# A change to a kernel

A Trainium2 kernel in raw Bass. Each change is traced through the code before it is run; then its result is given, and at the end why.

## The inputs

From the reference program:

~~~python
D_MODEL = 1024
BATCH = 1
SEQ = 2048
DEPTH = 2
A_EXPAND = 2
A_WIDTH = A_EXPAND * D_MODEL
A_GROUPS = 8
A_GROUP_DIM = A_WIDTH // A_GROUPS
CHUNK = 128
HEAD_DIM = 64
Q_HEADS = D_MODEL // HEAD_DIM
KV_HEADS = 2
Q_PER_KV = Q_HEADS // KV_HEADS
WINDOW = 128
ROPE_THETA = 10000.0
EPS = 1e-6
kernel_name = "yoco_gmlp_swa_sink_hybrid"
_drawn_inputs = setup_inputs
def setup_inputs(seed: int = 0) -> dict:
    key = jax.random.key(seed)
    ks = jax.random.split(key, 24)
    na = DEPTH // 2
    nb = DEPTH - na
    D = D_MODEL
    f32 = jnp.float32
    nrm = lambda k, shape, s: jax.random.normal(k, shape, f32) * s
    x = nrm(ks[0], (BATCH, SEQ, D), 1.0)
    c = nrm(ks[1], (BATCH, D), 1.0)
    positions = jnp.broadcast_to(jnp.arange(SEQ, dtype=jnp.int32)[None, :], (BATCH, SEQ))
    return {
        "x": x,
        "c": c,
        "positions": positions,
        "a_norm": 1.0 + nrm(ks[2], (na, D), 0.02),
        "a_ada_w": nrm(ks[3], (na, D, 3 * D), 0.5 * D ** -0.5),
        "a_ada_b": nrm(ks[4], (na, 3 * D), 0.01),
        "a_w_in": nrm(ks[5], (na, D, 3 * A_WIDTH), D ** -0.5),
        "a_ln_g": 1.0 + nrm(ks[6], (na, A_WIDTH), 0.02),
        "a_ln_b": nrm(ks[7], (na, A_WIDTH), 0.02),
        "a_w_s": nrm(ks[8], (na, A_GROUPS, CHUNK, CHUNK), CHUNK ** -0.5),
        "a_b_s": 1.0 + nrm(ks[9], (na, A_GROUPS, CHUNK), 0.02),
        "a_w_out": nrm(ks[10], (na, A_WIDTH, D), A_WIDTH ** -0.5),
        "kv_norm": 1.0 + nrm(ks[11], (D,), 0.02),
        "w_kv": nrm(ks[12], (D, 2 * KV_HEADS * HEAD_DIM), D ** -0.5),
        "b_norm": 1.0 + nrm(ks[13], (nb, D), 0.02),
        "b_ada_w": nrm(ks[14], (nb, D, 3 * D), 0.5 * D ** -0.5),
        "b_ada_b": nrm(ks[15], (nb, 3 * D), 0.01),
        "b_w_in": nrm(ks[16], (nb, D, 2 * Q_HEADS * HEAD_DIM), D ** -0.5),
        "b_sinks": nrm(ks[17], (nb, Q_HEADS), 0.5),
        "b_w_out": nrm(ks[18], (nb, Q_HEADS * HEAD_DIM, D), (Q_HEADS * HEAD_DIM) ** -0.5),
        "final_norm": 1.0 + nrm(ks[19], (D,), 0.02),
    }
def setup_inputs(seed=0):
    import zlib
    import numpy as np
    out = dict(_drawn_inputs(seed))
    spreads = {}
    factors = {'a_norm': 8.0,
     'a_ada_b': 8.0,
     'a_ln_g': 25.585,
     'a_ln_b': 24.779,
     'a_b_s': 8.0,
     'kv_norm': 25.763,
     'b_norm': 25.378,
     'b_ada_b': 8.0,
     'b_sinks': 64.0,
     'final_norm': 7.924}
    for name, (base, spread) in spreads.items():
        noise = np.random.default_rng([zlib.crc32(name.encode()), seed]).standard_normal(out[name].shape)
        drawn = base * np.exp(spread * noise) if base else spread * noise
        out[name] = __import__('jax').numpy.asarray(drawn.astype(out[name].dtype))
    for name, factor in factors.items():
        out[name] = (out[name] * factor).astype(out[name].dtype)
    return out
~~~

## The kernel

This version passes the check below. Parts that the changes do not touch are left out, as marked.

~~~python
import concourse.bass as bass
from concourse import mybir
from contextlib import ExitStack
F32 = mybir.dt.float32
F32R = mybir.dt.float32r
I32 = mybir.dt.int32
U32 = mybir.dt.uint32
ALU = mybir.AluOpType
ACT = mybir.ActivationFunctionType
AXIS_X = mybir.AxisListType.X
P = 128
D = 1024
SEQ = 2048
WIDTH = 2 * D
KT = D // P
T = 512
NG = SEQ // T
NC = T // P
GROUPS = 8
GD = WIDTH // GROUPS
FT = WIDTH // P
HEAD = 64
HEADS = D // HEAD
KVH = 2
# ... lines 25 to 33 left out
PI_BELOW = 3.1415925
# ... lines 35 to 37 left out
STEPS = 16
# ... lines 39 to 50 stand in the diff
    return kv, block, 4 * (2 * kv + st % 2)
def yoco_kernel(nc, x, c, positions, a_norm, a_ada_w, a_ada_b, a_w_in, a_ln_g, a_ln_b, a_w_s, a_b_s,
# ... lines 53 to 55 left out
    with ctx:
        base = (nc.sbuf_base + 63) // 64 * 64
        ctx.enter_context(nc.sbuf_tensor("arena", [P, (nc.sbuf_bytes_remaining - 256) // 4], F32))
        limit = nc.sbuf_top
        here = [base]
        K = 1024
# ... lines 62 to 65 left out
        def place(name, at, shape, dt):
            return nc.alloc_sbuf_tensor_at(name, [P] + shape, dt, offset=at)
        raw_at, whi_at, late_at = region(16 * K), region(16 * K), region(16 * K)
        h0_at, r1_at, r2_at, vy_at, x1_at = (region(16 * K), region(32 * K), region(32 * K),
                                             region(32 * K), region(16 * K))
        vyh_at = vy_at + 16 * K
# ... lines 72 to 87 left out
        gu = place("gu", gt + 4 * K, [2, T], F32)
        wz = place("wz", gt + 8 * K, [2, T], F32)
# ... lines 90 to 99 stand in the diff
        xt = place("xt", vy_at, [KT, T], F32)
        ob = place("ob", vy_at, [KT, T], F32)
        fn = place("fn", late_at, [D], F32)
        bt = place("bt", late_at + 4 * K, [2, 512], F32)
        hfx = place("hfx", late_at + 8 * K, [2, T], F32)
        junk = place("junk", late_at + 12 * K, [D], F32)
        xn = place("xn", vyh_at, [2, D], F32)
        xs = place("xs", r1_at, [NC, D], F32)
        cs = place("cs", vyh_at, [2, T], F32)
# ... lines 109 to 115 stand in the diff
        dst = place("dst", region(4 * K), [NC, KVH, P], F32R)
        vf = place("vf", region(2560), [5, P], F32)
        wst = place("wst", region(4 * K), [GROUPS, P], F32)
        rs = place("rs", region(4 * K), [GROUPS * P], F32)
        bsh = place("bsh", region(4 * K), [GROUPS * P], F32)
        gate_a = place("gate_a", region(4 * K), [D], F32)
        gate_b = place("gate_b", region(4 * K), [D], F32)
        ident = place("ident", region(512), [P], F32)
        ot_at = region(1024)
        ot = place("ot", ot_at, [2, P], F32)
        ones = place("ones", ot_at, [P], F32)
# ... lines 127 to 137 left out
        sinks, nsinks = small("sinks", HEADS), small("nsinks", HEADS)
        sc = small("sc", KT)
        sct = small("sct", KT)
        ga, sa, gb, sb_ = small("ga", KT), small("sa", KT), small("gb", KT), small("sb", KT)
        lngh, lnbh = small("lngh", FT), small("lnbh", FT)
# ... lines 143 to 145 left out
        ssq1, r1, r1t = small("ssq1", NC), small("r1", NC), small("r1t", NC)
# ... lines 147 to 153 left out
        freq, fexp, fbase, sign = small("freq", 1), small("fexp", 1), small("fbase", 1), small("sign", 1)
        assert used[0] <= small_at + SMALL
        assert here[0] <= limit, (here[0], limit)
        ps = ctx.enter_context(nc.psum_tensor("ps", [P, 4096], F32))
        def bank(b, n=512, at=0):
            return ps[:, 512 * b + at:512 * b + at + n]
        tables = nc.dram_tensor("rope_tables", [NG, P, 2, T], F32).ap()
        per = {}
        def sem(name, per_group=0):
            s = ctx.enter_context(nc.semaphore(name))
            per[name] = per_group
            return s
        def at(name, i, k):
            return per[name] * i + k
        raw_in = [sem(f"raw_in{q}", 16 * (UNITS // 2 + GROUPS)) for q in range(4)]
        kv_in = sem("kv_in", 16)
        x_in, x1_in, fn_in, cs_in = (sem("x_in", 16), sem("x1_in", 16), sem("fn_in", 16), sem("cs_in", 16))
        rows_in, ws_in, bs_in, bc_in = sem("rows_in"), sem("ws_in"), sem("bs_in"), sem("bc_in")
        ada_in = [sem(f"ada_in{r}") for r in range(4)]
        pos_in, tab_out = sem("pos_in"), sem("tab_out")
        y_out = sem("y_out", 64)
        piece_done, kv_full = sem("piece_done", PIECES), sem("kv_full", 4)
        pe_pro, ada_mm = sem("pe_pro"), sem("ada_mm")
        xt_full = sem("xt_full", 8)
        mix_full = sem("mix_full", 16)
        t1_full = sem("t1_full", 8)
# ... lines 180 to 183 left out
        x_sq, h_hi = sem("x_sq", 1), sem("h_hi", 8)
        v_gelu, u_gelu, z_tanh, y_hi = sem("v_gelu", 16), sem("u_gelu", 16), sem("z_tanh", 16), sem("y_hi", 16)
        x1_sq, x1_norm, kvn_hi, kv_copied = (sem("x1_sq", 4), sem("x1_norm", 4), sem("kvn_hi", 8),
                                             sem("kv_copied", 4))
        xt_copied = sem("xt_copied", 8)
        v_hi, d_hi, hb_hi, k_hi, k_dup = (sem("v_hi", 1), sem("d_hi", 1), sem("hb_hi", 8), sem("k_hi", 1),
# ... lines 190 to 193 left out
        sin_done = sem("sin_done")
        w_lo, kv_scaled, kv_split = sem("w_lo", 2 * UNITS), sem("kv_scaled", 1), sem("kv_split", 1)
        pool_pro, pool_mask = sem("pool_pro"), sem("pool_mask")
# ... lines 197 to 203 stand in the diff
        x1_ready, kvn_lo = sem("x1_ready", 4), sem("kvn_lo", 8)
        shifted, d_f, vd_lo, hb_f, hb_lo = (sem("shifted", 1), sem("d_f", 1), sem("vd_lo", 1), sem("hb_f", 8),
                                            sem("hb_lo", 8))
        rope_read, roped, k_lo, q_lo = sem("rope_read", 9), sem("roped", 9), sem("k_lo", 1), sem("q_lo", 8)
        m_ready, r_ready, o_done = sem("m_ready", 16), sem("r_ready", 16), sem("o_done", 16)
# ... lines 209 to 215 stand in the diff
            with eng.Fori(1, NG) as i:
# ... lines 217 to 229 left out
        def h_tile(kt, hl):
            return h_low[:, kt, hl, :] if kt < 4 else h_high[:, kt - 4, hl, :]
        @block.sync
        def _(sp):
# ... lines 234 to 265 left out
            def group(i):
                first = isinstance(i, int)
                def v_slab(j):
                    for ku in range(2):
                        if isinstance(j, int) and j == 0:
                            continue
                        unit(i, U_V // 2 + j, ku,
                             lambda kt: [wa[:, 4 * ku + kt:4 * ku + kt + 2, bass.ds(WIDTH + 512 * j, 512)]])
# ... lines 274 to 287 stand in the diff
                    .then_inc(x1_in, 16)
# ... lines 289 to 299 left out
                sp.wait_ge(piece_done, pieces(i, U_UZ + 15, 8))
                sp.dma_start(kv_raw[:], wkv).then_inc(kv_in, 16)
                with sp.Fori(1, 4) as k:
                    a_out_units(k)
                def b_units(s, after_last):
                    for ku in range(2):
                        unit(i, U_Q // 2 + s, ku,
                             lambda kt: [wb[:, 4 * ku + kt:4 * ku + kt + 2, bass.ds(512 * s, 512)]], after_last=after_last)
                b_units(0, True)
                sp.wait_ge(t1_full, at("t1_full", i, 8))
                if first:
                    sp.wait_ge(tab_out, 16 * NG)
                sp.dma_start(cs[:], tables[bass.ds(i, 1)].rearrange("o p a t -> (o p) a t")).then_inc(cs_in, 16)
                with sp.Fori(1, 4) as s:
                    b_units(s, False)
                for k in range(2):
# ... lines 316 to 342 left out
        def _(pool):
# ... lines 344 to 376 left out
            def lo(i, half, p, halves=(0, 1)):
                for hh in halves:
                    rows_ = slice(2 * hh, 2 * hh + 2)
                    pool.wait_ge(w_hi, at("w_hi", i, 2 * (2 * half + p) + hh + 1))
                    g.tensor_tensor(wlo[p][:, rows_], raw[p][:, rows_], whi[p][:, rows_].bitcast(F32),
                                    ALU.subtract).then_inc(w_lo, 1)
# ... lines 383 to 393 left out
            def group(i):
# ... lines 395 to 421 left out
                for st in range(STEPS + 2):
                    if st >= 2:
# ... lines 424 to 427 left out
                        g.tensor_tensor(pt[:, k % 2, 2:4].rearrange("p a (h q) -> p (a h) q", h=4),
                                        pt[:, k % 2, 0:2].bitcast(F32).rearrange("p a (h q) -> p (a h) q", h=4),
                                        keep[:, None, :].broadcast_to([P, 8, P]), ALU.mult).then_inc(pt_masked, 1)
                    if st < STEPS:
                        pool.wait_ge(r_ready, at("r_ready", i, st + 1))
# ... lines 433 to 447 stand in the diff
                    lo(i + 1, 0, 1)
# ... lines 449 to 458 left out
        def _(act):
# ... lines 460 to 474 left out
            def hi(i, half, p, extra=0, halves=(0, 1)):
                for hh in halves:
                    rows_ = slice(2 * hh, 2 * hh + 2)
                    arrived = raw_in[2 * p + hh]
                    act.wait_ge(arrived, at(arrived_name(p, hh), i, 16 * (half + 1 + extra)))
                    s.activation(whi[p][:, rows_], raw[p][:, rows_], ACT.Copy).then_inc(w_hi, 1)
# ... lines 481 to 484 left out
            def x_squares(n):
                for cnk in range(NC):
# ... lines 487 to 489 left out
                    last = squares(xs, ssq, cnk)
# ... lines 491 to 503 stand in the diff
                    act.wait_ge(roped, at("roped", i, n - 1))
                for q in range(4):
                    o = 32 * (q ^ 1)
                    last = s.activation(zb[32 * q:32 * q + 32, 2 * (n % 2), :], ps[o:o + 32, 512 * b:512 * b + 512],
                                        ACT.Copy)
                last.then_inc(swapped, 1)
# ... lines 510 to 529 left out
            def group(i):
                first = isinstance(i, int)
                def v_slab(j, extra=0):
                    hi(i, j + 1, 0, extra=extra)
                    for cnk in range(NC):
                        act.wait_ge(piece_done, pieces(i, U_V + 2 * j + 1, 2 * cnk + 2))
                        dst = vy[:, bass.ds(2048 * j, 2048)].rearrange("p (g c n) -> p g c n", g=2, c=NC)
                        s.activation(dst[:, :, cnk, :], bank(4 + cnk).rearrange("p (g n) -> p g n", g=2),
                                     ACT.Gelu_apprx_tanh).then_inc(v_gelu, 1)
                    hi(i, j + 1, 1, extra=extra)
# ... lines 540 to 549 stand in the diff
                    v_slab(3, 1)
                def uz_slab(g, peeled, units=True):
# ... lines 552 to 555 left out
                    for ft in range(2):
                        act.wait_ge(piece_done, pieces(i, U_UZ + 2 * g + 1, 2 * ft + 2))
                        s.activation(gu[:, ft, :], bank(ft), ACT.Gelu_apprx_tanh).then_inc(u_gelu, 1)
                    for ft in range(2):
                        act.wait_ge(piece_done, pieces(i, U_UZ + 2 * g + 1, 2 * ft + 6))
                        s.activation(wz[:, ft, :], bank(2 + ft), ACT.Tanh, scale=0.5).then_inc(z_tanh, 1)
                    if units:
                        hi(i, U_UZ // 2 + 1 + g, 1, extra=g + 2)
                def y_round(ku):
                    if ku == 1:
                        act.wait_ge(piece_done, pieces(i, U_UZ + 15, 8))
                    elif ku >= 2:
                        act.wait_ge(piece_done, pieces(i, U_AO + 2 * ku - 3, 8))
                    for t in range(4):
# ... lines 570 to 575 stand in the diff
                hi(i, 12, 0, extra=8)
# ... lines 577 to 581 left out
                hi(i, 13, 1, extra=8)
# ... lines 583 to 590 stand in the diff
                def x1_squares(cnk):
# ... lines 592 to 603 stand in the diff
                        s.activation(xt[:, 4 * hh:4 * hh + 4, P * cnk:P * cnk + P],
# ... lines 605 to 609 left out
                def copy_kv(cnk):
                    act.wait_ge(kv_full, at("kv_full", i, cnk + 1))
# ... lines 612 to 631 stand in the diff
                    s.activation(hb[:, kt, 0, :], zb[:, kt % 2, :], ACT.Copy).then_inc(hb_hi, 1)
# ... lines 633 to 648 stand in the diff
                s.activation(ks[64:P, 1, 0, P:5 * P], zb[64:P, 1, :], ACT.Copy).then_inc(k_hi, 1)
# ... lines 650 to 655 left out
                    .then_inc(k_dup, 1)
# ... lines 657 to 662 stand in the diff
                for st in range(STEPS + 3):
                    if 2 <= st <= STEPS + 1:
# ... lines 665 to 668 left out
                        s.activation(pt[:, k % 2, 0, :], bank(6), ACT.Copy).then_inc(pt_hi, 1)
# ... lines 670 to 678 left out
                    if st >= 3:
# ... lines 680 to 685 left out
                        s.activation(ot[64:P], low[:, :, 1, :], ACT.Copy).then_inc(o_low, 1)
                    for what, n in Q_AT_STEP.get(st, ()):
                        q_do[what](i, n)
                    for n in Z_AT_STEP.get(st, ()):
# ... lines 690 to 697 stand in the diff
                if first:
                    x_squares(1)
# ... lines 700 to 706 stand in the diff
                    h_round(i + 1)
# ... lines 708 to 722 left out
        def _(dve):
# ... lines 724 to 726 left out
            dve.wait_ge(pe_pro, 1)
            v.tensor_copy(vec[:], bank(0, ROWS)).then_inc(dve_pro, 1)
# ... lines 729 to 731 left out
            dve.wait_ge(act_pro, 1)
# ... lines 733 to 746 stand in the diff
                    dve.drain()
                    dve.wait_ge(ada_in[n % 4], 16 * (n // 4 + 1))
                    if kt == 0:
                        if piece >= 1:
                            dve.wait_ge(ada_mm, piece)
                        v.tensor_scalar(acc[:], adw[:, n % 4, :], sc[:, 0:1], None, ALU.mult) \
                            .then_inc(ada_used, 1)
                    else:
                        v.scalar_tensor_tensor(acc[:], adw[:, n % 4, :], sc[:, kt:kt + 1], acc[:],
                                               ALU.mult, ALU.add).then_inc(ada_used, 1)
# ... lines 757 to 762 left out
            def x_scale(n):
                dve.wait_ge(x_rstd, at("x_rstd", n, 1))
# ... lines 765 to 780 stand in the diff
            ada_sum(0)
            x_scale(0)
# ... lines 783 to 794 stand in the diff
                    dve.drain()
                    v.tensor_scalar(tab[:, 2, :], tab[:, 1, :], MAGIC, None, ALU.add)
                    dve.drain()
                    v.tensor_scalar(tab[:, 1, :], tab[:, 2, :], -MAGIC, None, ALU.add)
                    dve.drain()
                    v.scalar_tensor_tensor(tab[:, 2, :], tab[:, 1, :], -C1, tab[:, 0, :], ALU.mult, ALU.add)
                    dve.drain()
                    v.scalar_tensor_tensor(tab[:, 2, :], tab[:, 1, :], -C2, tab[:, 2, :], ALU.mult, ALU.add)
                    dve.drain()
                    v.scalar_tensor_tensor(tab[:, 2, :], tab[:, 1, :], -C3, tab[:, 2, :], ALU.mult, ALU.add)
# ... lines 805 to 814 stand in the diff
                dve.wait_ge(swapped, at("swapped", i, n + 1))
                v.tensor_tensor(whole, bank(b), cs[:, 0, :], ALU.mult).then_inc(rope_read, 1)
                v.tensor_tensor(other, other, cs[:, 1, :], ALU.mult)
                dve.drain()
                v.tensor_tensor(whole, whole, other, ALU.add).then_inc(roped, 1)
# ... lines 820 to 841 left out
            def group(i):
                first = isinstance(i, int)
# ... lines 844 to 848 left out
                if first:
                    for j in range(4):
# ... lines 851 to 863 stand in the diff
                    dve.wait_ge(piece_done, pieces(i, 0, 0))
                    dve.nop(nofuse=True)
                dve.drain()
                for cnk in range(NC):
                    last = v.bn_aggr(mv[:, cnk, :], stats[:, cnk].rearrange("p j s -> p (j s)"))
                last.then_inc(v_mean, 1)
# ... lines 870 to 902 left out
                def y_rest(ku):
                    dve.drain()
                    for t in range(4 * ku, 4 * ku + 4):
                        dve.wait_ge(y_hi, at("y_hi", i, t + 1))
                        y = y_hl[ku % 2]
                        v.tensor_tensor(y[:, t % 4, 1, :], vy[:, T * t:T * t + T], y[:, t % 4, 0, :].bitcast(F32),
                                        ALU.subtract).then_inc(y_lo, 1)
                uz_group(0, first)
                with dve.Fori(1, GROUPS - 1) as j:
# ... lines 912 to 919 stand in the diff
                    ins = v.tensor_tensor(tmp, bank(4 * n + cnk), gate[:, 512 * n:512 * n + 512], ALU.mult)
# ... lines 921 to 926 left out
                        ins.then_inc(signal, 1)
                dve.wait_ge(x1_in, at("x1_in", i, 16))
                if first:
                    dve.wait_ge(pool_pro, 1)
                v.tensor_copy(ks[:, :, :, 0:P], ks[:, :, :, 4 * P:5 * P].bitcast(F32))
                v.tensor_copy(vst[:, 0], vst[:, 4].bitcast(F32))
                v.tensor_copy(vf[:, 0, :], vf[:, 4, :]).then_inc(shifted, 1)
                def complete(k):
# ... lines 935 to 940 stand in the diff
                        dve.wait_ge(kvn_hi, at("kvn_hi", i, 2 * cnk + hh + 1))
                        v.tensor_tensor(kvn[:, cnk, 4 * hh:4 * hh + 4, 1, :],
# ... lines 943 to 954 stand in the diff
                dve.nop(nofuse=True)
                def hb_whole(kt):
                    dve.drain()
                    v.tensor_scalar(zb[:, kt % 2, :], xt[:, kt, :], gb[:, kt:kt + 1], sb_[:, kt:kt + 1],
                                    ALU.mult, ALU.add).then_inc(hb_f, 1)
                hb_whole(0)
                for kt in range(KT):
                    if kt + 1 < KT:
                        hb_whole(kt + 1)
# ... lines 964 to 978 stand in the diff
# ... lines 979 to 982 left out
                v.tensor_tensor(ks[64:P, 1, 1, P:5 * P], zb[64:P, 1, :], ks[64:P, 1, 0, P:5 * P].bitcast(F32),
                                ALU.subtract).then_inc(k_lo, 1)
                q_in(i, 1)
                q_out(i, 0)
# ... lines 987 to 992 stand in the diff
# ... lines 993 to 1059 left out
                for cnk in range(NC):
                    dve.wait_ge(x2_rstd, at("x2_rstd", i, cnk + 1))
                    v.scalar_tensor_tensor(x1[:, cnk, :], x1[:, cnk, :], r2[:, cnk:cnk + 1], fn[:],
                                           ALU.mult, ALU.mult).then_inc(final, 1)
            groups(dve, group)
        @block.tensor
        def _(pe):
            t_ = nc.tensor
            def split3(dst, stat, mov, start, stop):
                t_.matmul(dst, stat[0], mov[0], start=start, stop=False)
                t_.matmul(dst, stat[0], mov[1], start=False, stop=False)
                return t_.matmul(dst, stat[1], mov[0], start=False, stop=stop)
# ... lines 1072 to 1086 stand in the diff
                    last = t_.matmul(bank(b, 1, col + m), acc[:, P * m:P * m + P], ones[:, 0:1],
                                     start=True, stop=True)
                last.then_inc(ada_mm, 1)
            def ada_rows(piece):
                pe.wait_ge(ada_used, KT * (piece + 1))
                for n in range(2):
                    last = t_.matmul(bank(n), ones[:], acc[:, 512 * n:512 * n + 512], start=True, stop=True)
                last.then_inc(ada_mm, 1)
            def x_transposes(n, kts):
# ... lines 1096 to 1102 stand in the diff
            ada_columns(0, 7, P)
# ... lines 1104 to 1109 stand in the diff
                first = isinstance(i, int)
                def half_pieces(unit, piece, before=None, parity=None, ks=range(8)):
                    for k in ks:
                        j, hh = in_halves(parity, k)
# ... lines 1114 to 1120 left out
                def v_slab(j):
                    for ku in range(2):
# ... lines 1123 to 1130 left out
                        def piece(cnk, k):
                            kt = 4 * ku + k
                            tok = slice(P * cnk, P * cnk + P)
                            return split3(bank(4 + cnk), (h_tile(kt, 0)[:, tok], h_tile(kt, 1)[:, tok]),
                                          (whi[ku][:, k, :], wlo[ku][:, k, :]), kt == 0, kt == KT - 1)
# ... lines 1136 to 1142 stand in the diff
                        if j < 3:
                            ada_columns(2 + j, 2, KT * (j - 1))
                        else:
                            pe.wait_ge(dve_pro, 3)
                            ada_rows(5)
                    pe.wait_ge(dve_pro, 4)
# ... lines 1149 to 1249 left out
                def filler(f):
                    unit = U_Q + 2 + f // 8
                    ku = unit % 2
                    def bank_read(j):
                        if unit == 34:
                            q_read(j)
                        elif unit == 36:
                            q_read(4 + j)
                        elif unit == 38:
                            pe.wait_ge(zb_used, at("zb_used", i, 1 + j))
                    half_pieces(unit, feature_piece(ku, hb_of), bank_read, ku, (f % 8,))
# ... lines 1261 to 1280 left out
                def values(k):
                    kv, blk, h0 = step_of(k)
                    if k == 0:
                        pe.wait_ge(vd_lo, at("vd_lo", i, 1))
# ... lines 1285 to 1289 left out
                    t_.matmul(bank(7), vst[:, blk, kv, :], p4[:, 1, :], start=False, stop=False)
# ... lines 1291 to 1304 stand in the diff
                            return
                        if n == 0:
                            pe.wait_ge(zb_used, at("zb_used", i, 5 + cnk))
                        elif cnk == 2:
                            pe.wait_ge(pt_lo, at("pt_lo", i, 16))
                        elif cnk == 3:
                            pe.wait_ge(o_done, at("o_done", i, 16))
                    def piece(cnk, kk):
                        f = 4 * k + kk
                        tok = slice(P * cnk, P * cnk + P)
                        return split3(bank(4 * n + cnk), (oz[:, f, 0, tok], oz[:, f, 1, tok]),
# ... lines 1316 to 1330 stand in the diff
                def x_ahead(n, kts, read):
# ... lines 1332 to 1362 left out
~~~

## The check

Each version is built for the chip and then run in the instruction-level simulator with its race detector on. The run must end, and the outputs must be finite and agree with the reference within bounds. A version can fail by a data race, a semaphore race, a deadlock, NaN or inf, wrong values, a read of memory that it has not written, or a refusal by the build. The simulator fills memory that was never written with NaN and refuses most reads of bytes that still belong to an earlier tile.

## Change 1, to the kernel above

~~~diff
--- before.py
+++ after.py
@@ -39,12 +39,13 @@
 ROW_C, ROW_AN, ROW_KVN, ROW_BN, ROW_LNG, ROW_LNB, ROW_AB, ROW_BB = 0, 8, 16, 24, 32, 48, 64, 80
 ROWS = 96
 SMALL = 1536
-HALF_AT_STEP = {3: (36, 0), 4: (36, 1), 6: (37, 0), 7: (37, 1), 8: (38, 0), 9: (38, 1), 11: (39, 0), 12: (39, 1),
-                13: (40, 0), 14: (40, 1), 16: (41, 0), 17: (41, 1)}
-Q_AT_STEP = {3: (("in", 4),), 4: (("in", 5), ("out", 4)), 5: (("in", 6), ("out", 5), ("in", 7)),
+HALF_AT_STEP = {3: [(36, 0)], 4: [(36, 1)], 5: [(37, 0)], 6: [(37, 1)], 7: [(38, 0)], 8: [(38, 1)], 10: [(39, 0)],
+                11: [(39, 1)], 12: [(40, 0)], 14: [(40, 1)], 16: [(41, 0)], 17: [(41, 1), (42, 0), (42, 1)]}
+Q_AT_STEP = {3: (("in", 4),), 4: (("in", 5), ("out", 4), ("in", 6)), 5: (("out", 5), ("in", 7)),
              6: (("out", 6), ("out", 7))}
-Z_AT_STEP = {8: (0,), 9: (1,), 10: (2, 3), 14: (4, 5), 15: (6, 7)}
+Z_AT_STEP = {8: (0,), 9: (1, 2), 10: (3,), 13: (4,), 14: (5,), 15: (6, 7)}
 OZ_AT_STEP = {11: (0,), 12: (1, 2), 13: (3,)}
+FILLERS = [5] + [3] * 13 + [2] * 2
 LAST = [(0, 0), (0, 1), (0, 2), (1, 0), (1, 1), (0, 3), (1, 2), (1, 3)]
 def step_of(st):
     kv, block = st // 8, (st % 8) // 2
@@ -90,10 +91,10 @@
         cc = place("cc", gt + 14 * K, [2, P], F32)
         wsg = place("wsg", gt + 15 * K, [P], F32)
         adw = place("adw", r2_at, [4, D], F32)
-        acc = place("acc", r2_at + 16 * K, [D], F32)
-        tabi = place("tabi", r2_at + 20 * K, [T], I32)
-        tab = place("tab", r2_at + 22 * K, [3, T], F32)
-        tabo = place("tabo", r2_at + 28 * K, [2, T], F32)
+        acc = place("acc", late_at, [D], F32)
+        tabi = place("tabi", r2_at, [NG, T], I32)
+        tabo = place("tabo", late_at, [2, 2, T], F32)
+        tab = place("tab", late_at + 8 * K, [3, T], F32)
         vy = place("vy", vy_at, [GROUPS * 2 * T], F32)
         rows = place("rows", vy_at, [P], F32)
         wsn = place("wsn", vy_at + 4 * K, [GROUPS, P], F32)
@@ -109,7 +110,7 @@
         pp = place("pp", vyh_at + 4 * K, [2, 4, P], F32)
         zb = place("zb", vyh_at + 8 * K, [4, T], F32)
         kf = place("kf", vyh_at + 12 * K, [NC, P], F32)
-        df = place("df", vyh_at + 14 * K, [NC, P], F32)
+        df = place("df", late_at + 8 * K, [NC, P], F32)
         x1 = place("x1", x1_at, [NC, D], F32)
         ks = place("ks", region(10 * K), [KVH, 2, 5 * P], F32R)
         vst = place("vst", region(5 * K), [5, KVH, P], F32R)
@@ -197,7 +198,7 @@
         x_rstd, v_rstd, x1_rstd, x2_rstd = sem("x_rstd", 1), sem("v_rstd", 1), sem("x1_rstd", 4), sem("x2_rstd", 4)
         p_norm, pt_masked = sem("p_norm", 16), sem("pt_masked", 16)
         dve_pro, ada_used = sem("dve_pro"), sem("ada_used")
-        x_norm, h_f, h_lo = sem("x_norm", 1), sem("h_f", 8), sem("h_lo", 8)
+        x_norm, h_lo = sem("x_norm", 1), sem("h_lo", 8)
         v_mean = sem("v_mean", 1)
         vs_ready, z_used, mix_used, y_done, y_lo = (sem("vs_ready", 8), sem("z_used", 16), sem("mix_used", 16),
                                                     sem("y_done", 8), sem("y_lo", 16))
@@ -209,7 +210,8 @@
         pt_lo = sem("pt_lo", 16)
         zb_used, oz_f, oz_lo = sem("zb_used", 8), sem("oz_f", 8), sem("oz_lo", 8)
         bo_read, x2_ready, final = sem("bo_read", 8), sem("x2_ready", 4), sem("final", 4)
-        tab_ready, sign_done = sem("tab_ready"), sem("sign_done")
+        tab_ready, sign_done, ga_done, rs_done = (sem("tab_ready"), sem("sign_done"), sem("ga_done"),
+                                                  sem("rs_done"))
         block = ctx.enter_context(nc.Block())
         def groups(eng, body):
             body(0)
@@ -274,14 +276,14 @@
                 if first:
                     for j in range(4):
                         v_slab(j)
-                        if j >= 1:
-                            sp.wait_ge(tab_ready, j)
-                        sp.dma_start(tabi[:], positions[:, T * j:T * j + T].broadcast_to([P, T])) \
-                            .then_inc(pos_in, 16)
                         ada_piece(2 + j)
                 else:
                     with sp.Fori(1, 4) as j:
                         v_slab(j)
+                if first:
+                    sp.wait_ge(ada_used, 6 * KT)
+                    sp.dma_start(tabi[:], positions.rearrange("o (n t) -> o n t", n=NG).broadcast_to([P, NG, T])) \
+                        .then_inc(pos_in, 16)
                 if not first:
                     sp.wait_ge(y_out, at("y_out", i, 0))
                 sp.dma_start(x1[:], x[0, bass.ds(T * i, T), :].rearrange("(c p) d -> p c d", p=P)) \
@@ -433,15 +435,13 @@
                         g.tensor_tensor(pp[:, st % 2], pp[:, st % 2],
                                         rden[:, st % 2, :, None].broadcast_to([P, 4, P]), ALU.mult) \
                             .then_inc(p_norm, 1)
-                    if st in HALF_AT_STEP:
-                        n, hh = HALF_AT_STEP[st]
+                    for n, hh in HALF_AT_STEP.get(st, ()):
                         lo(i, n // 2, n % 2, (hh,))
                 if first:
                     x_stage(1)
                 else:
                     with pool.If(i < NG - 1):
                         x_stage(i + 1)
-                lo(i, 21, 0)
                 lo(i, 21, 1)
                 def ahead():
                     lo(i + 1, 0, 0)
@@ -491,13 +491,19 @@
                 last.then_inc(x_sq, 1)
             def h_round(n):
                 for kt in range(KT):
-                    act.wait_ge(h_f, at("h_f", n, kt + 1))
-                    s.activation(h_tile(kt, 0), hfx[:, kt % 2, :], ACT.Copy).then_inc(h_hi, 1)
+                    act.wait_ge(xt_full, at("xt_full", n, kt + 1))
+                    if kt >= 2:
+                        act.wait_ge(h_lo, at("h_lo", n, kt - 1))
+                    for dst_ in (hfx[:, kt % 2, :], h_tile(kt, 0)):
+                        last = s.activation(dst_, bank(kt % 4), ACT.Identity, bias=sa[:, kt:kt + 1],
+                                            scale=ga[:, kt:kt + 1])
+                    last.then_inc(h_hi, 1)
             hi(0, 0, 0)
             hi(0, 0, 1)
             act.wait_ge(dve_pro, 1)
             s.activation(sct[:], vec[:, ROW_C:ROW_C + KT], ACT.Tanh, scale=0.5).then_inc(act_pro, 1)
             x_squares(0)
+            act.wait_ge(ga_done, 1)
             h_round(0)
             def swap_halves(i, n, b):
                 if n >= 2:
@@ -540,10 +546,6 @@
                 if first:
                     for j in range(4):
                         v_slab(j, 1 if j == 3 else 0)
-                        act.wait_ge(tab_ready, j + 1)
-                        s.activation(tabo[:], tabo[:], ACT.Sin).then_inc(sin_done, 1)
-                        act.wait_ge(sign_done, j + 1)
-                        act.dma_start(tables[j], tabo[:]).then_inc(tab_out, 16)
                 else:
                     with act.Fori(0, 3) as j:
                         v_slab(j)
@@ -570,6 +572,13 @@
                         act.wait_ge(y_done, at("y_done", i, 2 * ku + t // 2 + 1))
                         s.activation(y_hl[ku % 2][:, t, 0, :], vy[:, T * (4 * ku + t):T * (4 * ku + t) + T],
                                      ACT.Copy).then_inc(y_hi, 1)
+                def sines(js):
+                    for j in js:
+                        act.wait_ge(tab_ready, j + 1)
+                        s.activation(tabo[:, j % 2], tabo[:, j % 2], ACT.Sin).then_inc(sin_done, 1)
+                    for j in js:
+                        act.wait_ge(sign_done, j + 1)
+                        act.dma_start(tables[j], tabo[:, j % 2]).then_inc(tab_out, 16)
                 uz_slab(0, first)
                 with act.Fori(1, 7) as j:
                     uz_slab(j, False)
@@ -583,8 +592,12 @@
                 act.wait_ge(kv_scaled, at("kv_scaled", i, 1))
                 s.activation(kv_hi[:], kv_raw[:], ACT.Copy).then_inc(kv_rounded, 1)
                 y_round(2)
+                if first:
+                    sines((0, 1))
                 hi(i, 14, 0, extra=8)
                 hi(i, 14, 1, extra=8)
+                if first:
+                    sines((2, 3))
                 y_round(3)
                 hi(i, 15, 0, extra=8)
                 hi(i, 15, 1, extra=8)
@@ -592,12 +605,6 @@
                     act.drain()
                     act.wait_ge(x1_ready, at("x1_ready", i, cnk + 1))
                     squares(x1, ssq1, cnk).then_inc(x1_sq, 1)
-                def normalise(cnk):
-                    act.wait_ge(x1_rstd, at("x1_rstd", i, cnk + 1))
-                    if cnk >= 2:
-                        act.wait_ge(t1_full, at("t1_full", i, 2 * (cnk - 1)))
-                    s.activation(xn[:, cnk % 2, :], x1[:, cnk, :], ACT.Copy, scale=r1[:, cnk:cnk + 1]) \
-                        .then_inc(x1_norm, 1)
                 def kvn_round(cnk):
                     for hh in range(2):
                         act.wait_ge(t1_full, at("t1_full", i, 2 * cnk + hh + 1))
@@ -612,20 +619,17 @@
                     s.activation(kf[:, cnk, :], bank(cnk, P), ACT.Copy)
                     s.activation(vf[:, cnk + 1, :], bank(cnk, P, P), ACT.Copy).then_inc(kv_copied, 1)
                 x1_squares(0)
-                normalise(0)
                 x1_squares(1)
-                normalise(1)
                 kvn_round(0)
                 x1_squares(2)
-                normalise(2)
                 kvn_round(1)
                 x1_squares(3)
-                normalise(3)
+                hi(i, 16, 0, extra=8, halves=(0,))
                 kvn_round(2)
+                hi(i, 16, 0, extra=8, halves=(1,))
                 act.wait_ge(shifted, at("shifted", i, 1))
                 copy_kv(0)
                 kvn_round(3)
-                hi(i, 16, 0, extra=8)
                 copy_kv(1)
                 for kt in range(KT):
                     act.wait_ge(hb_f, at("hb_f", i, kt + 1))
@@ -633,16 +637,9 @@
                     if kt in (1, 3):
                         copy_kv(2 if kt == 1 else 3)
                 hi(i, 16, 1, extra=8)
-                act.drain()
-                s.activation(vst[:, 1:5, :, 0:HEAD], vf[:, 1:5, :].rearrange("p b (k d) -> p b k d", k=KVH),
-                             ACT.Copy).then_inc(v_hi, 1)
-                act.wait_ge(d_f, at("d_f", i, 1))
-                s.activation(dst[:, :, :, 0:HEAD], df[:].rearrange("p b (k d) -> p b k d", k=KVH), ACT.Copy) \
-                    .then_inc(d_hi, 1)
                 act.wait_ge(kt_full, at("kt_full", i, 1))
                 act.wait_ge(hb_lo, at("hb_lo", i, 8))
                 swap_halves(i, 0, 4)
-                act.wait_ge(vd_lo, at("vd_lo", i, 1))
                 q_in(i, 0)
                 act.wait_ge(roped, at("roped", i, 1))
                 s.activation(ks[0:64, 0, 0, P:5 * P], zb[0:64, 1, :], ACT.Copy)
@@ -657,6 +654,12 @@
                 q_out(i, 1)
                 q_in(i, 2)
                 q_in(i, 3)
+                act.drain()
+                s.activation(vst[:, 1:5, :, 0:HEAD], vf[:, 1:5, :].rearrange("p b (k d) -> p b k d", k=KVH),
+                             ACT.Copy).then_inc(v_hi, 1)
+                act.wait_ge(d_f, at("d_f", i, 1))
+                s.activation(dst[:, :, :, 0:HEAD], df[:].rearrange("p b (k d) -> p b k d", k=KVH), ACT.Copy) \
+                    .then_inc(d_hi, 1)
                 q_out(i, 2)
                 q_out(i, 3)
                 hi(i, 17, 1, extra=8)
@@ -690,8 +693,7 @@
                         z_act(i, n)
                     for n in OZ_AT_STEP.get(st, ()):
                         oz_round(i, n)
-                    if st in HALF_AT_STEP:
-                        n, hh = HALF_AT_STEP[st]
+                    for n, hh in HALF_AT_STEP.get(st, ()):
                         hi(i, n // 2, n % 2, extra=8, halves=(hh,))
                 for n in range(4, 8):
                     oz_round(i, n)
@@ -700,7 +702,6 @@
                 else:
                     with act.If(i < NG - 1):
                         x_squares(i + 1)
-                hi(i, 21, 0, extra=8)
                 hi(i, 21, 1, extra=8)
                 def ahead():
                     hi(i + 1, 0, 0)
@@ -733,14 +734,6 @@
             v.scalar_tensor_tensor(sct[:], sct[:], 1.0, cols(ROW_C, KT), ALU.add, ALU.mult)
             dve.drain()
             v.tensor_scalar(sc[:], sct[:], 0.5, None, ALU.mult)
-            dve.wait_ge(pe_pro, 2)
-            v.tensor_copy(wst[:].rearrange("p g t -> p (g t)"), ps[:, 512:1536]).then_inc(dve_pro, 1)
-            dve.wait_ge(pe_pro, 3)
-            v.tensor_copy(rs[:], ps[:, 512:1536])
-            dve.wait_ge(bs_in, 16)
-            v.tensor_scalar(bsh[:], bsh[:], 0.5, None, ALU.mult)
-            dve.wait_ge(bc_in, 48)
-            v.tensor_scalar(nsinks[:], sinks[:], -1.0, None, ALU.mult)
             def ada_sum(piece):
                 for kt in range(KT):
                     n = KT * piece + kt
@@ -765,16 +758,8 @@
                 for cnk in range(NC):
                     last = v.tensor_scalar(xs[:, cnk, :], xs[:, cnk, :], x_rs[:, cnk:cnk + 1], None, ALU.mult)
                 last.then_inc(x_norm, 1)
-            def h_stage(n):
-                def whole(kt):
-                    dve.drain()
-                    dve.wait_ge(xt_full, at("xt_full", n, kt + 1))
-                    v.tensor_scalar(hfx[:, kt % 2, :], bank(kt % 4), ga[:, kt:kt + 1], sa[:, kt:kt + 1],
-                                    ALU.mult, ALU.add).then_inc(h_f, 1)
-                whole(0)
-                for kt in range(KT):
-                    if kt + 1 < KT:
-                        whole(kt + 1)
+            def h_stage(n, kts=range(KT)):
+                for kt in kts:
                     dve.wait_ge(h_hi, at("h_hi", n, kt + 1))
                     v.tensor_tensor(h_tile(kt, 1), hfx[:, kt % 2, :], h_tile(kt, 0).bitcast(F32), ALU.subtract) \
                         .then_inc(h_lo, 1)
@@ -783,12 +768,23 @@
             ada_sum(1)
             dve.wait_ge(ada_mm, 2)
             ada_columns(7, P, ROW_AB, ROW_AN, ga[:], sa[:])
+            v.tensor_copy(lngh[:, 0:1], lngh[:, 0:1]).then_inc(ga_done, 1)
             h_stage(0)
+            dve.wait_ge(pe_pro, 2)
+            v.tensor_copy(wst[:].rearrange("p g t -> p (g t)"), ps[:, 512:1536]).then_inc(dve_pro, 1)
+            dve.wait_ge(pe_pro, 3)
+            v.tensor_copy(rs[:], ps[:, 512:1536]).then_inc(rs_done, 1)
+            dve.wait_ge(bs_in, 16)
+            v.tensor_scalar(bsh[:], bsh[:], 0.5, None, ALU.mult)
+            dve.wait_ge(bc_in, 48)
+            v.tensor_scalar(nsinks[:], sinks[:], -1.0, None, ALU.mult)
             def table(j):
-                dve.wait_ge(pos_in, 16 * (j + 1))
-                v.tensor_scalar(tab[:, 0, :], tabi[:], freq[:], None, ALU.mult)
-                if j >= 1:
-                    dve.wait_ge(tab_out, 16 * j)
+                dve.drain()
+                dve.wait_ge(pos_in, 16)
+                v.tensor_scalar(tab[:, 0, :], tabi[:, j, :], freq[:], None, ALU.mult)
+                if j >= 2:
+                    dve.wait_ge(tab_out, 16 * (j - 1))
+                    dve.nop(nofuse=True)
                 for m, turn in ((0, 0.25), (1, 0.0)):
                     dve.drain()
                     v.tensor_scalar(tab[:, 1, :], tab[:, 0, :], 1.0 / TWO_PI, turn, ALU.mult, ALU.add)
@@ -805,10 +801,13 @@
                     dve.drain()
                     v.tensor_scalar(tab[:, 2, :], tab[:, 2, :], turn * TWO_PI, PI_BELOW, ALU.add, ALU.min)
                     dve.drain()
-                    last = v.tensor_scalar(tabo[:, m, :], tab[:, 2, :], -PI_BELOW, None, ALU.max)
+                    last = v.tensor_scalar(tabo[:, j % 2, m, :], tab[:, 2, :], -PI_BELOW, None, ALU.max)
                 last.then_inc(tab_ready, 1)
-                dve.wait_ge(sin_done, j + 1)
-                v.tensor_scalar(tabo[:, 1, :], tabo[:, 1, :], sign[:], None, ALU.mult).then_inc(sign_done, 1)
+            def signs(js):
+                for j in js:
+                    dve.wait_ge(sin_done, j + 1)
+                    v.tensor_scalar(tabo[:, j % 2, 1, :], tabo[:, j % 2, 1, :], sign[:], None, ALU.mult) \
+                        .then_inc(sign_done, 1)
             def rope(i, n, b):
                 whole, other = zb[:, 2 * (n % 2) + 1, :], zb[:, 2 * (n % 2), :]
                 dve.drain()
@@ -851,13 +850,11 @@
                         ada_sum(2 + j)
                         if j == 1:
                             v.tensor_tensor(gate_a[:], gate_a[:], ps[:, 0:1024], ALU.add).then_inc(dve_pro, 1)
-                        table(j)
                         v_stats(j)
                     dve.wait_ge(ada_mm, 5)
                     ada_columns(2, 0, ROW_BB, ROW_BN, gb[:], sb_[:])
                     dve.wait_ge(ada_mm, 6)
                     v.tensor_tensor(gate_b[:], gate_b[:], ps[:, 0:1024], ALU.add).then_inc(dve_pro, 1)
-                    dve.wait_ge(tab_out, 16 * NG)
                 else:
                     with dve.Fori(0, 4) as j:
                         v_stats(j)
@@ -912,8 +909,17 @@
                     uz_group(j, False)
                 y_rest(0)
                 uz_group(GROUPS - 1, False)
-                for ku in range(1, 4):
-                    y_rest(ku)
+                y_rest(1)
+                if first:
+                    table(0)
+                    table(1)
+                y_rest(2)
+                if first:
+                    signs((0, 1))
+                    table(2)
+                    table(3)
+                    signs((2, 3))
+                y_rest(3)
                 def residual(n, cnk, ready, gate, tmp, done, signal):
                     dve.drain()
                     dve.wait_ge(piece_done, ready)
@@ -935,6 +941,12 @@
                     n, cnk = LAST[k]
                     residual(n, cnk, pieces(i, U_AO + 6, 2 * k + 2), gate_a, bt[:, k % 2, :], None,
                              x1_ready if n == 1 else None)
+                def normalise(cnk):
+                    dve.wait_ge(x1_rstd, at("x1_rstd", i, cnk + 1))
+                    if cnk >= 2:
+                        dve.wait_ge(t1_full, at("t1_full", i, 2 * (cnk - 1)))
+                    v.tensor_scalar(xn[:, cnk % 2, :], x1[:, cnk, :], r1[:, cnk:cnk + 1], None, ALU.mult) \
+                        .then_inc(x1_norm, 1)
                 def kvn_rest(cnk):
                     for hh in range(2):
                         dve.wait_ge(xt_copied, at("xt_copied", i, 2 * cnk + hh + 1))
@@ -943,12 +955,17 @@
                                         xt[:, 4 * hh:4 * hh + 4, P * cnk:P * cnk + P],
                                         kvn[:, cnk, 4 * hh:4 * hh + 4, 0, :].bitcast(F32), ALU.subtract) \
                             .then_inc(kvn_lo, 1)
-                for k in range(6):
+                for k in range(5):
                     complete(k)
+                normalise(0)
+                complete(5)
+                normalise(1)
                 kvn_rest(0)
                 complete(6)
+                normalise(2)
+                kvn_rest(1)
                 complete(7)
-                kvn_rest(1)
+                normalise(3)
                 kvn_rest(2)
                 kvn_rest(3)
                 dve.wait_ge(xt_copied, at("xt_copied", i, 8))
@@ -964,15 +981,6 @@
                     dve.wait_ge(hb_hi, at("hb_hi", i, kt + 1))
                     v.tensor_tensor(hb[:, kt, 1, :], zb[:, kt % 2, :], hb[:, kt, 0, :].bitcast(F32), ALU.subtract) \
                         .then_inc(hb_lo, 1)
-                dve.wait_ge(kv_copied, at("kv_copied", i, 4))
-                v.tensor_tensor(df[:], vf[:, 1:5, :], vf[:, 0:4, :], ALU.subtract).then_inc(d_f, 1)
-                dve.wait_ge(v_hi, at("v_hi", i, 1))
-                v.tensor_tensor(vst[:, 1:5, :, HEAD:P], vf[:, 1:5, :].rearrange("p b (k d) -> p b k d", k=KVH),
-                                vst[:, 1:5, :, 0:HEAD].bitcast(F32), ALU.subtract)
-                dve.drain()
-                dve.wait_ge(d_hi, at("d_hi", i, 1))
-                v.tensor_tensor(dst[:, :, :, HEAD:P], df[:].rearrange("p b (k d) -> p b k d", k=KVH),
-                                dst[:, :, :, 0:HEAD].bitcast(F32), ALU.subtract).then_inc(vd_lo, 1)
                 dve.wait_ge(cs_in, at("cs_in", i, 16))
                 dve.nop(nofuse=True)
                 rope(i, 0, 4)
@@ -987,6 +995,15 @@
                 q_out(i, 1)
                 q_in(i, 2)
                 q_in(i, 3)
+                dve.wait_ge(kv_copied, at("kv_copied", i, 4))
+                v.tensor_tensor(df[:], vf[:, 1:5, :], vf[:, 0:4, :], ALU.subtract).then_inc(d_f, 1)
+                dve.wait_ge(v_hi, at("v_hi", i, 1))
+                v.tensor_tensor(vst[:, 1:5, :, HEAD:P], vf[:, 1:5, :].rearrange("p b (k d) -> p b k d", k=KVH),
+                                vst[:, 1:5, :, 0:HEAD].bitcast(F32), ALU.subtract)
+                dve.drain()
+                dve.wait_ge(d_hi, at("d_hi", i, 1))
+                v.tensor_tensor(dst[:, :, :, HEAD:P], df[:].rearrange("p b (k d) -> p b k d", k=KVH),
+                                dst[:, :, :, 0:HEAD].bitcast(F32), ALU.subtract).then_inc(vd_lo, 1)
                 q_out(i, 2)
                 q_out(i, 3)
                 for st in range(STEPS + 3):
@@ -1072,15 +1089,6 @@
             pe.wait_ge(pool_pro, 1)
             pe.wait_ge(rows_in, 16 * 8)
             t_.transpose(bank(0, ROWS), rows[0:ROWS, :], ident[0:ROWS, 0:ROWS]).then_inc(pe_pro, 1)
-            pe.wait_ge(pool_mask, 1)
-            for g in range(GROUPS):
-                last = t_.transpose(ps[:, 512 + P * g:512 + P * g + P], wsn[:, g, :], ident[:])
-            last.then_inc(pe_pro, 1)
-            pe.wait_ge(dve_pro, 2)
-            for n in range(2):
-                last = t_.matmul(bank(1 + n), ones[:], wst[:, 4 * n:4 * n + 4, :].rearrange("p g t -> p (g t)"),
-                                 start=True, stop=True)
-            last.then_inc(pe_pro, 1)
             def ada_columns(piece, b, col):
                 pe.wait_ge(ada_used, KT * (piece + 1))
                 for m in range(KT):
@@ -1096,7 +1104,7 @@
                 pe.wait_ge(x_norm, at("x_norm", n, 1))
                 for kt in kts:
                     if kt >= 4:
-                        pe.wait_ge(h_f, at("h_f", n, kt - 3))
+                        pe.wait_ge(h_hi, at("h_hi", n, kt - 3))
                     for cnk in range(NC):
                         last = t_.transpose(bank(kt % 4, P, P * cnk), xs[:, cnk, P * kt:P * kt + P], ident[:])
                     last.then_inc(xt_full, 1)
@@ -1104,6 +1112,17 @@
             x_transposes(0, range(4))
             ada_columns(1, 7, P + KT)
             x_transposes(0, range(4, 8))
+            pe.wait_ge(h_hi, 8)
+            pe.wait_ge(pool_mask, 1)
+            for g in range(GROUPS):
+                last = t_.transpose(ps[:, 512 + P * g:512 + P * g + P], wsn[:, g, :], ident[:])
+            last.then_inc(pe_pro, 1)
+            pe.wait_ge(dve_pro, 2)
+            for n in range(2):
+                last = t_.matmul(bank(1 + n), ones[:], wst[:, 4 * n:4 * n + 4, :].rearrange("p g t -> p (g t)"),
+                                 start=True, stop=True)
+            last.then_inc(pe_pro, 1)
+            pe.wait_ge(rs_done, 1)
             def weights(i, unit, hh):
                 pe.wait_ge(w_lo, at("w_lo", i, 2 * unit + hh + 1))
             def group(i):
@@ -1136,7 +1155,6 @@
                         half_pieces(U_V + 2 * j + ku, piece, bank_read, ku)
                 v_slab(0)
                 if first:
-                    pe.wait_ge(h_f, at("h_f", i, 8))
                     ada_rows(2)
                     for j in range(1, 4):
                         v_slab(j)
@@ -1291,14 +1309,16 @@
                     t_.matmul(bank(7), dst[:, blk, kv, :], p4[:, 2, :], start=False, stop=False)
                     t_.matmul(bank(7), dst[:, blk, kv, :], p4[:, 3, :], start=False, stop=True).then_inc(pv_full, 1)
                 for st in range(STEPS):
+                    f = sum(FILLERS[:st])
                     logits(st)
-                    filler(3 * st)
+                    filler(f)
                     if st >= 3:
                         values(st - 3)
-                    filler(3 * st + 1)
+                    filler(f + 1)
                     if st >= 1:
                         p_transposes(st - 1)
-                    filler(3 * st + 2)
+                    for k in range(2, FILLERS[st]):
+                        filler(f + k)
                 def b_out(k, n, ks_):
                     def bank_read(cnk):
                         if k > 0:
@@ -1316,15 +1336,16 @@
                                       (whi[n][:, kk, :], wlo[n][:, kk, :]), f == 0, f == KT - 1)
                     half_pieces(U_BO + 2 * k + n, piece, bank_read, n, ks_)
                 pe.wait_ge(oz_lo, at("oz_lo", i, 4))
-                b_out(0, 0, range(4))
                 values(STEPS - 3)
+                b_out(0, 0, range(2))
                 p_transposes(STEPS - 1)
-                b_out(0, 0, range(4, 8))
+                b_out(0, 0, range(2, 6))
                 values(STEPS - 2)
+                b_out(0, 0, range(6, 8))
                 pe.wait_ge(p_exp, at("p_exp", i, STEPS))
-                b_out(0, 1, range(4))
+                b_out(0, 1, range(2))
                 values(STEPS - 1)
-                b_out(0, 1, range(4, 8))
+                b_out(0, 1, range(2, 8))
                 pe.wait_ge(oz_lo, at("oz_lo", i, 8))
                 b_out(1, 0, range(8))
                 b_out(1, 1, range(2))
~~~

### Trace

**Step 1. The hunks in order.**
- Schedules: `HALF_AT_STEP` becomes lists and gains (42,0),(42,1); `Q_AT_STEP`, `Z_AT_STEP` shift; `FILLERS` is new.
- Arena: `acc`, `tabo`, `tab` move to `late_at`; `tabi` grows to [NG, T] at `r2_at`; `df` moves to `late_at + 8K`.
- Semaphores: `h_f` goes; `ga_done`, `rs_done` arrive.
- sync: one positions DMA after `ada_used >= 6*KT`.
- pool: loops over lists; `lo(i, 21, 0)` leaves the tail.
- act: `h_round` writes `hfx` and `h_tile` from PSUM; sines move to the y rounds; `normalise` leaves; half 16,0 is split; the `vst`/`dst` rounding moves later.
- dve: `wst`/`rs` work moves after `h_stage(0)`; `h_stage` only subtracts; tables move to y_rest; `normalise` arrives; the `df` block moves.
- pe: `wsn` transposes move after the x transposes; `h_hi` replaces `h_f`; filler and `b_out` orders change.

**Step 2. Counts of the schedules.** Halves: steps 3 to 17 give 36 to 41 twice each, then 42,0 and 42,1. `lo(i, 42 // 2, 0, (hh,))` is unit half 21, slot 0, which the removed `lo(i, 21, 0)` did. The order 41,1 then 42 at step 17 keeps the w_hi and w_lo order on both engines; only the x squares and x_stage now follow. `range(STEPS + 2)` on pool reaches 17; act's `STEPS + 3` also. `FILLERS` sums to 5 + 39 + 4 = 48, six units of eight, as 3*16 was. Step 0 takes f = 0 to 4, step 1 starts at 5, step 15 at 46 and takes 46, 47. Complete.

**Step 3. Filler against halves.** Does a filler need a half that is scheduled behind a p step that needs that filler's successor? Units are U_Q+2+f//8. `unit == 34, 36, 38` set parity, and U_Q+2 is even, so six units run to U_Q+7. `HALF_AT_STEP` begins at 36 and ends with 42. `hi(i, 16..17, …)` covers units 32 to 35, so U_Q = 32 and fillers run units 34 to 39; 40 to 43 are b_out. Fillers 0–7 unit 34, 8–15 unit 35, 16–23 unit 36 with halves at act steps 3 and 4. PE step s, for s from 1 to 14, starts at f = 5 + 3(s−1). f = 16 is met at PE step 4 (14,15,16), its third filler, after values(1) and p_transposes(3). Act step 3 needs logits of step 3 at most, and `pt` of k = 1 (st−2), o of k = 0. values(0) is issued at PE step 3, p_transposes(1) at step 2. All precede.
Half (36,1): f = 20 at PE step 5 (17,18,19) → step 6; act step 4. Half (37,0) at act step 5, f = 24 at PE step 7. (38,0) at act 7, f = 32 at PE step 10 (32). (39,0) at act 10: f = 40 is PE step 13 (41 starts 13+… 5+36 = 41), so f = 40 is the last filler of step 12. Act 10 needs values(7), issued at PE step 10. (39,1) at act 11, f = 41 at PE step 13.
The write of slot 0 for unit 38 overwrites unit 36, read through f = 23, PE step 7 (23 first). Act step 7 needs values(4) at PE step 7, after filler(23). Act's wait for piece_done is likely not needed there beyond sp's reload of raw; a wait would be satisfied. Unit 37 at act step 5 over 35 (f 8–15, PE step 4 second filler): fine. Unit 40 at act step 12 over unit 38 (f 32–39 done at PE step 12): f = 39 is its second filler. Act step 12 needs at most r of step 12, whose logits precede; if act waits for f = 39 with softmax 12 earlier in its step, PE at 12 needs values(9) and p_transposes(11), fed by act step 11 and by the pt of k = 10 at the start of act step 12. No cycle. Unit 41 at act steps 16, 17 over unit 39, f 47 at PE 15. PE step 15 needs p_transposes(14), p of act 14/15; before 16. Unit 42 over unit 40 at act step 17: this needs b_out(0,0) to finish, all eight.

**Step 4. The tail of PE against act step 17.** PE order: `b_out(0,0,range(2))`, p_transposes(15), range(2,6), `values(14)`, range(6,8), p_exp wait, b_out(0,1,range(2)), `values(15)`, rest. Act step 17 runs pt of k = 15 and o of k = 14, then (41,1), (42,0), (42,1). Reading `whi[0]` is finished after range(6,8). p_exp 16 came at act step 15. b_out(0,1) range(2): half_pieces with k in 0,1; `in_halves(parity, k)` is left out; presumably k = 0 is half 0 and k = 1 is half 1. Unit 41's half 0 comes at act 16, half 1 at act 17 before 42. Then b_out(0,0) must not depend on act 17's later items: range(2,6) includes second half of unit 40, at act 14. `values(14)` needs pt of k = 14, act 16. Range(2) and range(2,6) hold the waits `zb_used 5+cnk` for n == 0: `Z_AT_STEP` 4 at 13, 5 at 14, 6,7 at 15. Fine. Values(15) needs pt k = 15, act 17, before (42). For act 17's o(14): values(14) precedes 42-dependents. No cycle; bank(7) for n = 1, cnk 3 waits `o_done 16`, which only comes at act 18, after act 17's (42,0) needing b_out(0,0) only. Closed.

**Step 5. The new h_round.** Act writes `hfx[:, kt % 2, :]` and `h_tile(kt, 0)` from `bank(kt % 4)`; guard `h_lo >= kt − 1` for kt ≥ 2: kt = 2 waits h_lo 1, so DVE has read hfx slot 0. `h_hi` increments on the second; does it imply the first `hfx` write landed? Both are ACT instructions in a strict FIFO and the Trainium skill gives that queue as in order; the passing code's `kf`/`vf` pair uses one increment likewise, though that is no rule. 

The correction to that: the increment sits on the later of two same-queue writes, and the Trainium skill calls ScalarE strict FIFO, with a semaphore update firing at instruction completion. The PE guard `h_hi >= kt − 3` gives 1 at kt = 4 (bank 0) and 4 at kt = 7 (bank 3), after both reads of the bank. This closes on `last.then_inc(h_hi, 1)`. `ga`, `sa` are covered by `ga_done`, on a later DVE copy of `lngh`; its first writer is left out.

**Step 6. The prologue on PE.** `pe.wait_ge(h_hi, 8)` frees banks 1 and 2 before the `wsn` transposes into `ps[:, 512:1536]`. DVE, after `h_stage(0)`, waits `pe_pro` 2 and gives `dve_pro` 2; PE then writes banks 1, 2 and gives `pe_pro` 3; `rs_done` holds the later PE work until `rs` is copied. `dve_pro` still reaches 3 with gate_a and 4 with gate_b. No cycle.

**Step 7. Normalise on DVE.** `LAST` has n = 1 at k = 3, 4, 6, 7, so x1_ready is 1 after complete(3), 2 after complete(4). `normalise(0)` follows complete(4); act's squares 0 and 1 need only that. `kvn_rest(0)` needs act's kvn_round(0), fed by normalise(0). Complete(6) gives x1_ready 3 for squares(2); normalise(2) waits it and `t1_full` 2, the transposes of chunk 0. Normalise(3) follows complete(7) and squares(3), which precede kvn_round(2). No cycle.

**Step 8. The late `vst`/`dst` block.** Act gives v_hi after q_in(3), then waits d_f; DVE gives d_f before waiting v_hi. Consistent. `df` at late+8K covers 2 KiB, within `hfx` only; DVE's reads of `hfx` are earlier in its own order, with drains of DVE between. `act.wait_ge(vd_lo…)` went; the next `hfx` write is h_round(i + 1), a whole softmax phase later, and `values(0)` waits vd_lo.

**Step 9. Arena moves of the tables.** `acc` (late, 4 KiB) is last read by `ada_rows(5)`; DVE waits `ada_mm` 6 before any table, and `tabo` overwrites it later. `tabi` over `adw` (8 of 16 KiB) is loaded after `ada_used >= 6*KT`, that is 48, the last read. `tab` at late+8K to 14K meets `hfx` and `junk`, used before and after. Whether the unseen `fn` load or `y_hl` meets late or r2 then cannot be settled from printed lines.

**Step 10. The tables' handshake by hand.** DVE: table(0), table(1) (no tab_out wait, since j < 2), y_rest(2), signs((0, 1)), table(2). Act, sines((0, 1)): Sin on slot 0 and slot 1, then

`act.wait_ge(sign_done, j + 1)`
`act.dma_start(tables[j], tabo[:, j % 2]).then_inc(tab_out, 16)`

for j = 0 and j = 1. Nothing waits for DMA 0 before DMA 1 starts; signs gives sign_done 1 and then 2 with no wait on tab_out between. Both DMAs are therefore in flight on one semaphore. Table(2) then does `dve.wait_ge(tab_out, 16 * (j - 1))`, that is 16, and overwrites slot 0, `tabo[:, 0]`, which DMA 0 reads.

Can 16 be reached otherwise than by DMA 0 whole? The Trainium skill says a DMA's 16 comes as separate +1s from up to 16 engines and that a wait can pass early when two DMAs in flight share one semaphore, the second's early completions filling the count. So 16 may be made of, say, 12 from DMA 0 and 4 from DMA 1. Does being on one ACT queue help? The skill says completion is not FIFO per issuing engine. Not closed.

The old code kept one in flight: table(j) waited `16 * j` with j DMAs issued. For table(3) the wait is 32 and exactly two DMAs have been issued, since DMA 2 needs sign_done 3 after table(3); that one is sound. The wait of sp at `16 * NG` is a full total. So the single fault is the wait at 16 in table(2). Elsewhere the kernel splits `raw_in` and `ada_in` four ways for streams with several transfers.

**Step 11. Weighing.** The schedules, the h stage, the normalise move and the late value block hold on the printed lines. The wait of table(2) can be met by increments of DMA 0 and DMA 1 together, on every run of the first group, because the two are always unordered. A race on `tabo` slot 0 is its consequence, but the ambiguous wait is met first. The doubts about unseen arena neighbours rank below. The forecast is a semaphore race.

Verdict before the run: it fails with a semaphore race (chance of passing: 20 in 100).

### Result

The version failed with a semaphore race.

~~~text
SemaphoreRace: DVE (I-3893) waits for semaphore $118 tab_out >= 16, which can be met by Activation (I-1850) (incremented it to 16) and also by Activation (I-1852) (incremented it to 32): on hardware the wait may pass after either.
~~~

## Trying a fix

Step 10's fault: DVE I-3893 is `table(2)` waiting for `tab_out` 16, which Activation I-1850 and I-1852 can both supply. Waiting for 32 counts both stores. Besides, `bt` covers `tabo` slot 1, so `complete` needs all 64, which the removed `16 * NG` wait supplied.

~~~diff
--- before.py
+++ after.py
@@ -784,5 +784,5 @@
                 v.tensor_scalar(tab[:, 0, :], tabi[:, j, :], freq[:], None, ALU.mult)
                 if j >= 2:
-                    dve.wait_ge(tab_out, 16 * (j - 1))
+                    dve.wait_ge(tab_out, 32)
                     dve.nop(nofuse=True)
                 for m, turn in ((0, 0.25), (1, 0.0)):
@@ -921,4 +921,7 @@
                     signs((2, 3))
                 y_rest(3)
+                if first:
+                    dve.wait_ge(tab_out, 16 * NG)
+                    dve.nop(nofuse=True)
                 def residual(n, cnk, ready, gate, tmp, done, signal):
                     dve.drain()
~~~

Only two stores are issued before `table(2)` and `table(3)` wait, because the third needs `sign_done` 3, given after `table(3)`; so 32 means both landed. The full 64 before `complete` frees the bytes that `bt` takes. The wait for 64 closes no cycle: ScalarE issues all four stores before `y_round(3)`, whose results `y_rest(3)` needs. The main risk is a second fault in the left-out neighbours of the moved tiles, such as `tabi` in `r2_at`. Chance of passing: 70 in 100.

The patched version passed the check.

The run confirms that a wait for 32 ends the ambiguity; it passed in the simulator and was not run on a chip. The patch cures the fault but orders more than needed: `table(2)`, which rewrites slot 0, also waits for slot 1's store, giving up that overlap. The same one-semaphore count makes `complete` wait for all four stores. No run tested that second wait alone.

## Why change 1 failed

The Trainium skill's page on DMA decides it: completion is not FIFO per issuing engine, and two DMAs sharing a semaphore can fill a count together. On a chip, slot 0 may be rewritten while its store still reads it. Before the change, `table(j)` waited for all stores issued so far, and `tabo` lay in `r2_at`, clear of `bt`; only the move of `tabo` to `late_at`, together with its second slot, made `complete` need the wait for `16 * NG`.

The trace in hindsight. Step 10 decided it, with the right wait, value and pair of DMAs. Step 10 is false in "the single fault": the change also removed `dve.wait_ge(tab_out, 16 * NG)`, and no printed wait then keeps `complete` from writing `bt` over `tabo[:, 1]` while a table DMA may still read it.

Step 8 is false in "within `hfx` only": `df` starts at `late_at + 8 * K`, where `tab` also lies.

Step 2 is false in "only the x squares and x_stage now follow": `oz_round` for 4 to 7 follows too. Step 3 is false in saying that `unit == 34, 36, 38` set parity: those branches choose bank waits, and `ku = unit % 2` sets the parity. Step 3 also rested on left-out softmax lines and a guess ("not needed there"). Step 4 guessed `in_halves` ("presumably").

Step 9 left the arena neighbours open and missed `bt`, whose placement over `tabo[:, 1]` is printed. The patched version keeps the placements and schedules and adds the wait for 64 before `complete`. The simulator found no fault there.

To carry over. When a change lets two DMAs on one semaphore be in flight together, check each wait for a partial total: a wait for the first DMA's 16 can be met by the second's increments, so either wait for the total of all DMAs in flight or give each buffer slot its own semaphore.
